# A change to a kernel

A Trainium2 kernel in raw Bass. Each change is traced through the code before it is run; then its result is given, and at the end why.

## The inputs

From the reference program:

~~~python
D_MODEL = 1024
BATCH = 1
SEQ = 512
DEPTH = 2
CHUNK = 64
N_META = 16
D_FF = 2816
N_BRANCH = 3
BRANCH_W = 512
RW_HEADS = 8
RW_HEAD = 64
RW_LORA_W = 64
RW_LORA_A = 64
RW_LORA_G = 128
RW_COLS = 3 * BRANCH_W + RW_LORA_W + RW_LORA_A + RW_LORA_G
RW_GN_EPS = 64e-5
ML_HEADS = 4
ML_HEAD = 128
ML_CONV = 4
ML_CHUNK = 64
ML_COLS = 4 * BRANCH_W + 2 * ML_HEADS
DSA_HEADS = 8
DSA_HEAD = 64
DSA_LATENT = 128
IDX_HEADS = 8
IDX_HEAD = 64
TOPK_MAX = 256
QBLOCK = 128
DSA_COLS = BRANCH_W + DSA_LATENT + IDX_HEADS * IDX_HEAD + IDX_HEAD + IDX_HEADS
GATE_COLS = N_BRANCH * D_MODEL
N_IN = RW_COLS + ML_COLS + DSA_COLS + GATE_COLS
NORM_EPS = 1e-6
kernel_name = "hybrid_rwkv7_mlstm_dsa_macaron_encoder"
_drawn_inputs = setup_inputs
def setup_inputs(seed: int = 0) -> dict:
    key = jax.random.key(seed)
    ks = iter(jax.random.split(key, 32))
    f32 = jnp.float32
    def nrm(shape, scale):
        return jax.random.normal(next(ks), shape, f32) * scale
    return {
        "x": nrm((BATCH, SEQ, D_MODEL), 1.0),
        "meta_tokens": nrm((N_META, D_MODEL), 1.0),
        "norm_gain": 1.0 + nrm((DEPTH, 6, D_MODEL), 0.02),
        "ffn_w_in": nrm((DEPTH, 2, D_MODEL, 2 * D_FF), D_MODEL ** -0.5),
        "ffn_w_out": nrm((DEPTH, 2, D_FF, D_MODEL), D_FF ** -0.5),
        "w_in": nrm((DEPTH, D_MODEL, N_IN), D_MODEL ** -0.5),
        "rw_mu": jax.random.uniform(next(ks), (DEPTH, RW_COLS), f32),
        "rw_w0": jnp.linspace(-6.5, -1.5, BRANCH_W, dtype=f32) + nrm((DEPTH, BRANCH_W), 0.1),
        "rw_w_up": nrm((DEPTH, RW_LORA_W, BRANCH_W), RW_LORA_W ** -0.5),
        "rw_a0": nrm((DEPTH, BRANCH_W), 0.1),
        "rw_a_up": nrm((DEPTH, RW_LORA_A, BRANCH_W), RW_LORA_A ** -0.5),
        "rw_g_up": nrm((DEPTH, RW_LORA_G, BRANCH_W), RW_LORA_G ** -0.5),
        "rw_k_k": 0.85 + nrm((DEPTH, BRANCH_W), 0.02),
        "rw_k_a": 1.0 + nrm((DEPTH, BRANCH_W), 0.02),
        "rw_r_k": nrm((DEPTH, RW_HEADS, RW_HEAD), 0.1),
        "rw_gn_gain": 1.0 + nrm((DEPTH, BRANCH_W), 0.02),
        "rw_gn_bias": nrm((DEPTH, BRANCH_W), 0.02),
        "ml_conv_w": nrm((DEPTH, ML_CONV, 2 * BRANCH_W), ML_CONV ** -0.5),
        "ml_conv_b": nrm((DEPTH, 2 * BRANCH_W), 0.02),
        "ml_i_bias": nrm((DEPTH, ML_HEADS), 0.1),
        "ml_f_bias": jnp.linspace(3.0, 6.0, ML_HEADS, dtype=f32) + nrm((DEPTH, ML_HEADS), 0.1),
        "ml_norm_gain": 1.0 + nrm((DEPTH, BRANCH_W), 0.02),
        "dsa_kv_norm": 1.0 + nrm((DEPTH, DSA_LATENT), 0.02),
        "dsa_w_uk": nrm((DEPTH, DSA_HEADS, DSA_HEAD, DSA_LATENT), DSA_HEAD ** -0.5),
        "dsa_w_uv": nrm((DEPTH, DSA_HEADS, DSA_LATENT, DSA_HEAD), DSA_LATENT ** -0.5),
        "w_branch": nrm((DEPTH, N_BRANCH, BRANCH_W, D_MODEL), BRANCH_W ** -0.5),
        "w_out": nrm((DEPTH, D_MODEL, D_MODEL), D_MODEL ** -0.5),
    }
def setup_inputs(seed=0):
    import zlib
    import numpy as np
    out = dict(_drawn_inputs(seed))
    spreads = {}
    factors = {'rw_k_k': 3.073,
     'rw_gn_gain': 2.938,
     'ml_conv_b': 2.812,
     'ml_i_bias': 64.0,
     'ml_norm_gain': 2.836,
     'dsa_kv_norm': 3.766}
    for name, (base, spread) in spreads.items():
        noise = np.random.default_rng([zlib.crc32(name.encode()), seed]).standard_normal(out[name].shape)
        drawn = base * np.exp(spread * noise) if base else spread * noise
        out[name] = __import__('jax').numpy.asarray(drawn.astype(out[name].dtype))
    for name, factor in factors.items():
        out[name] = (out[name] * factor).astype(out[name].dtype)
    return out
~~~

## The kernel

This version passes the check below. Parts that the changes do not touch are left out, as marked.

~~~python
import math
from contextlib import ExitStack
import numpy as np
import concourse.bass as bass
from concourse import mybir
F32 = mybir.dt.float32
F32R = mybir.dt.float32r
ALU = mybir.AluOpType
ACT = mybir.ActivationFunctionType
AX = mybir.AxisListType.X
ds = bass.ds
P = 128
D_MODEL, SEQ, N_META, DEPTH, D_FF = 1024, 512, 16, 2, 2816
T = SEQ + N_META
H2 = T // 2
KD = D_MODEL // P
# ... lines 17 to 33 left out
G_NORM, G_CONVW, G_CONVB, G_MU, G_W0, G_A0, G_KK, G_KA, G_RK, G_GG, G_GB, G_MLN, G_KVN = (
    0, 48, 80, 88, 102, 106, 110, 114, 118, 122, 126, 130, 134)
G_END = 135
# ... lines 37 to 41 left out
QT = [(0, N_META)] + [(N_META + P * j, P) for j in range(SEQ // P)]
ST_ = [(s, min(P, T - s)) for s in range(0, T, P)]
class Cut:
    def __init__(self, t0):
        self.t0 = t0
# ... lines 47 to 49 left out
    def of(self, ap):
        return ap[:, self.t0:T].rearrange("p (a n) -> p a n", a=self.a)
WHOLE, TOKENS = Cut(0), Cut(N_META)
# ... lines 53 to 66 left out
def build_program(nc, x, meta_tokens, norm_gain, ffn_w_in, ffn_w_out, w_in, rw_mu, rw_w0, rw_w_up,
# ... lines 68 to 71 left out
    with ctx:
# ... lines 73 to 77 left out
        def S(name):
            if name not in named:
                if len(named) == len(signals):
                    signals.append(sem(f"signal{len(signals)}"))
                named[name] = signals[len(named)]
            return named[name]
        def sb(stack, name, shape, dt=F32, side="left"):
            names[name] = names.get(name, 0) + 1
            return stack.enter_context(nc.sbuf_tensor(f"{name}_{names[name]}", shape, dt, side=side))
# ... lines 87 to 91 left out
        ssq = nc.alloc_sbuf_tensor_at("ssq", [P, 3, T], F32, offset=nc.sbuf_base - 3 * T * 4)
# ... lines 93 to 99 left out
        prm = sb(ctx, "prm", [P, G_END])
        rs = sb(ctx, "rs", [P, T])
# ... lines 102 to 104 left out
        act_evac, dve_evac = sem("act_evac"), sem("dve_evac")
# ... lines 106 to 140 left out
        class Params:
# ... lines 142 to 170 left out
            def out(self, v, bank):
                v.wait_ge(S("params_turned"), 1)
                nc.vector.tensor_copy(prm[:], bank[:, 0:G_END]).then_inc(S("params"), 1)
        def phase_start(st):
            xt = sb(st, "xt", [P, 5, D_MODEL])
            firstp = Params(st)
            with nc.Block() as block:
# ... lines 178 to 231 left out
                def _(v):
                    nc.vector.memset(fo[:], 0.0).then_inc(dve_own, 1)
                    nc.vector.memset(ssq[:], 0.0).then_inc(dve_own, 1)
# ... lines 235 to 240 left out
        class Lead:
# ... lines 242 to 248 left out
            def gain(self, k):
# ... lines 250 to 253 left out
            def scalar(self, act, between=None):
# ... lines 255 to 260 left out
                for k in range(KD):
                    act.wait_ge(S("h_new"), k + 1)
                    if self.later:
                        nc.scalar.activation(uh[:, k], h[:, k], ACT.Copy, scale=self.gain(k)).then_inc(S("u_high"), 1)
                    if k >= 2:
                        act.wait_ge(S("h_summed"), k - 1)
                    nc.scalar.activation(self.ring[k % 2], h[:, k], ACT.Square).then_inc(S("squares"), 1)
                    if between and self.later:
                        between(act, k)
                if self.later:
                    act.wait_ge(S("recip"), 2)
                    nc.scalar.activation(rs[:], rs[:], ACT.Sqrt).then_inc(S("rs"), 1)
                else:
                    self.root(act, 1)
                    for k in range(KD):
                        act.wait_ge(S("normed"), k + 1)
                        nc.scalar.activation(uh[:, k], self.ring[k % 4], ACT.Copy).then_inc(S("u_high"), 1)
                        if between:
                            between(act, k)
            def column_sums(self, src, first, last):
                for j, (t0, n) in enumerate(ST_):
                    ins = nc.tensor.matmul(self.sums[0:n, 64 * j:64 * j + 64], src[:, t0:t0 + n], ones[:, 0:64],
                                           start=first and j == 0, stop=last, skip_group_check=True)
                return ins
# ... lines 285 to 294 left out
            def tensor_post(self, pe):
                self.column_sums(ssq[:, 2], True, False)
                self.column_sums(ssq[:, 1], False, True).then_inc(S("summed"), 1)
# ... lines 298 to 300 left out
            def tensor_square(self, pe, k):
                pe.wait_ge(S("squares"), k + 1)
                if not self.later:
                    self.column_sums(self.ring[k % 2], k == 0, k == KD - 1).then_inc(S("h_summed"), 1)
# ... lines 305 to 310 left out
            def factor(self, v, own, x):
# ... lines 312 to 318 left out
            def vector(self, v):
# ... lines 320 to 325 left out
                def low(k):
                    v.wait_ge(S("u_high"), k + 1)
                    nc.vector.scalar_tensor_tensor(out=ul[:, k], in0=h[:, k], scalar=self.gain(k),
                                                   in1=uh[:, k].bitcast(F32), op0=ALU.mult, op1=ALU.subtract
                                                   ).then_inc(S("u_low"), 1)
                for k in range(KD):
                    own(nc.vector.tensor_tensor(fo[:, k], fo[:, k], self.spread, ALU.mult))
                    nc.vector.tensor_tensor(h[:, k], h[:, k], fo[:, k], ALU.add).then_inc(S("h_new"), 1)
# ... lines 334 to 340 left out
                if self.later:
                    own(nc.vector.tensor_scalar(halves(rs[:]), self.wide_sums, 1.0 / D_MODEL, EPS, ALU.mult, ALU.add))
                    v.sem_inc(S("sums_read"), 1)
                    nc.vector.reciprocal(rs[:], rs[:]).then_inc(S("recip"), 1)
# ... lines 345 to 347 left out
                def subtract(k):
# ... lines 349 to 372 left out
        class Out:
# ... lines 374 to 379 left out
            def put(self, act, m, ready):
                cut = self.cut
                ps = PS[:, 2 * (m % 4):2 * (m % 4) + cut.a, 0:cut.n]
                act.wait_ge(self.done, ready)
# ... lines 384 to 387 left out
                nc.scalar.activation(cut.of(ssq[:, m % 2]), ps, ACT.Square).then_inc(S("out_squares"), 1)
                nc.scalar.activation(cut.of(fo[:, m]), ps, ACT.Copy, scale=self.gs[:, m:m + 1]
                                     ).then_inc(S("out_put"), 1)
            def add(self, v):
                for m in range(1, KD - 1):
# ... lines 393 to 398 left out
                    nc.vector.tensor_tensor(ssq[:, 2, t], ssq[:, 2, t] if m > 1 else ssq[:, 0, t], ssq[:, m % 2, t],
                                            ALU.add).then_inc(S("added"), 1)
        def phase_ffn(hh, hl, l, which, pre, gain, cut):
            with ExitStack() as st:
# ... lines 403 to 416 left out
                with nc.Block() as block:
# ... lines 418 to 437 left out
                    def _(g):
                        def low(n, r, nk):
                            g.wait_ge(S("high"), n + 1)
                            g.sem_inc(S("pool_passed"), 1)
                            g.tensor_tensor(WL[:, r, 0:nk], W[:, r, 0:nk], WH[:, r, 0:nk].bitcast(F32), ALU.subtract
                                            ).then_inc(S("split"), 1)
# ... lines 444 to 457 left out
                        def tile(i, s):
                            pe.wait_ge(dve_evac, 4 * i + s + 1)
                            for q in range(2):
                                pe.wait_ge(S("split"), 8 * i + 2 * s + q + 1 + R)
                                for j in range(4):
                                    product(s, (2 * s + q) % R, j, 4 * q + j)
# ... lines 464 to 503 left out
                    def _(act):
                        def high(n, turn, r, nk):
# ... lines 506 to 508 left out
                            nc.scalar.activation(WH[:, r, 0:nk], W[:, r, 0:nk], ACT.Copy).then_inc(S("high"), 1)
                        def silu(i, j):
                            act.wait_ge(S("gate_out"), 2 * i + j + 1)
                            nc.scalar.activation(sg[:, j, cut.t0:T], sg[:, j, cut.t0:T], ACT.Silu).then_inc(act_evac, 1)
# ... lines 513 to 535 left out
                    def _(v):
                        lead.vector(v)
                        v.wait_ge(S("rs"), 1)
                        v.wait_ge(S("unit_done"), 2 * R)
                        with v.Fori(0, NI) as i:
                            for j in range(2):
# ... lines 542 to 552 left out
                                v.wait_ge(act_evac, 2 * i + j + 1)
# ... lines 554 to 559 left out
                                nc.vector.tensor_tensor(part(hl), of_hid, part(hh).bitcast(F32), ALU.subtract
# ... lines 561 to 563 left out
                        out.add(v)
                        if nextp:
                            v.wait_ge(S("gs"), 1)
                            nextp.out(v, PS[:, 0])
            clear()
# ... lines 569 to 581 stand in the diff
            made = lambda s, m: (s - 1) * KD + m - EARLY
            units = [("b", 0, m, 0) for m in range(KD)]
            for s in (1, 2):
                for m in range(KD):
                    if made(s, m) >= 0:
                        units += [("g", s, m, 0), ("g", s, m, 4)]
                    units += [("b", s, m, 0)]
            units += [("o", 0, m, k0) for m in range(KD) for k0 in (0, 4)]
            NU = len(units)
            at_unit = {u: i for i, u in enumerate(units)}
            gate_ps = lambda n: PS[:, 2 * (n % 2):2 * (n % 2) + cut.a, 0:cut.n]
            branch_ps = lambda q: PS[:, 4 + 2 * (q % 2):4 + 2 * (q % 2) + cut.a, 0:cut.n]
            NG = 2 * KD - EARLY
            done = S("unit_done")
            out = Out(st, gain, 1.0, done, cut)
            with nc.Block() as block:
# ... lines 598 to 609 left out
                def _(g):
                    for u in range(R, NU):
                        g.wait_ge(S("high"), u - R + 1)
                        g.tensor_tensor(WL[:, u % R], W[:, u % R], WH[:, u % R].bitcast(F32), ALU.subtract
                                        ).then_inc(S("split"), 1)
                @block.scalar
                def _(act):
                    def high(u):
# ... lines 618 to 635 stand in the diff
                        if u < KD:
                            nc.scalar.activation(gates[:, u, cut.t0:T], gates[:, u, cut.t0:T], ACT.Sigmoid).then_inc(S("first_gate"), 1)
                        elif u < KD + EARLY:
                            x = vg[:, u - KD, cut.t0:T]
                            nc.scalar.activation(x, x, ACT.Sigmoid).then_inc(S("first_gate"), 1)
                        if u < R:
                            continue
# ... lines 643 to 650 stand in the diff
                def _(pe):
                    for u, (kind, s, m, k0) in enumerate(units):
# ... lines 653 to 655 left out
                        if kind == "g":
                            if k0 == 0 and n >= 2:
                                pe.wait_ge(act_evac, n - 1)
                            dst, x, high_, low_, nk = gate_ps(n), k0, uh, ul, KD
# ... lines 660 to 666 stand in the diff
                                    pe.wait_ge(act_evac, NG - 1 + m)
                                elif m < 4:
                                    pe.wait_ge(S("multiplied"), 3 * KD - 3 + m)
                                else:
# ... lines 671 to 678 stand in the diff
                                half = cut.span(a)
                                last = exact(dst[:, a], WH[:, u % R, j], WL[:, u % R, j], high_[:, x + j, half],
                                             low_[:, x + j, half], x + j == 0, x + j == nk - 1)
                        last.then_inc(done, 1)
                    pe.wait_ge(S("out_put"), KD - 3)
                    for _ in range(7):
                        nc.tensor.matmul(PS[:, 0, 0:P], ones[:], ones[:], start=True, stop=True)
                @block.vector
# ... lines 687 to 704 stand in the diff
                            v.wait_ge(done, at_unit["b", s, m, 0] + 1)
                            if n >= 0:
# ... lines 707 to 717 stand in the diff
                    out.add(v)
        def phase_end(st):
# ... lines 720 to 745 left out
        def phase_rwkv(pj, pj_dsa, tok, y_of, l, st):
# ... lines 747 to 774 left out
            RAW = 4
# ... lines 776 to 785 left out
            with nc.Block() as block:
                @block.sync
                def _(sp):
                    for u in range(dense.RING):
                        dense.load(sp, u)
                    for dst, src in ((lora[0:64], rw_w_up), (lora[64:P], rw_a_up), (gup[:], rw_g_up)):
                        sp.dma_start(dst, src[ds(l, 1)].rearrange("a k n -> (a k) n")).then_inc(loaded, 16)
# ... lines 793 to 805 left out
                def _(v):
# ... lines 807 to 812 left out
                    v.wait_ge(S("rs"), 1)
                    def scaled(i):
                        v.wait_ge(S("d_unit"), max(4, dense.per * (i + 1)))
                        t, n = i - nrw, P if i - nrw < 9 else 80
                        if i < nrw:
                            if i >= RAW:
                                v.wait_ge(S("copied"), i - RAW + 1)
                            dst = raw[:, i % RAW]
                        else:
                            dst = pj_dsa[t][0:n]
# ... lines 823 to 844 left out
                    nc.vector.tensor_tensor(s1[:], s2[:], s1[:], ALU.subtract).then_inc(S("logs"), 1)
# ... lines 846 to 884 left out
                def _(act):
                    def sigmoid(i):
                        act.wait_ge(S("lora"), i + 1)
                        m = i % 4
                        dst, c = (s1[:, m], G_W0) if i < 4 else (a_[:, m], G_A0)
                        nc.scalar.activation(halves(dst), slot(i), ACT.Sigmoid, bias=col(c, m)
                                             ).then_inc(S("sigmoid"), 1)
                    def decay(dst, src, scale):
                        nc.scalar.activation(dst, src, ACT.Exp, scale=scale).then_inc(S("decays"), 1)
# ... lines 894 to 898 left out
                    def after(given):
# ... lines 900 to 913 left out
                    nc.scalar.activation(th[0:64], pj[0:64, T_WA], ACT.Tanh).then_inc(S("th"), 1)
# ... lines 915 to 933 left out
                    nc.scalar.activation(s4[:], kh, ACT.Square).then_inc(S("kappa_squares"), 1)
# ... lines 935 to 1029 left out
            with nc.Block() as block:
                @block.vector
                def _(v):
                    own = Chain(v, dve_own)
                    tt = nc.vector.tensor_tensor
                    def add_inputs(p, c):
# ... lines 1036 to 1038 left out
                        tt(state[:], sps, nn[:, c], ALU.add).then_inc(S("state"), 1)
                    nc.vector.memset(state[:], 0.0).then_inc(S("state"), 1)
                    for g in range(NG):
# ... lines 1042 to 1062 left out
                        tt(za[:], zps, zb[:], ALU.add).then_inc(S("powers"), 1)
                        v.wait_ge(S("last_factor"), g + 1)
                        tt(zb[:], zps, za[:], ALU.add).then_inc(S("inverse"), 1)
# ... lines 1066 to 1115 left out
                def _(p):
                    msk = pairmask[:].unsqueeze(1).broadcast_to([P, GC, 4, 64])
                    for g in range(NG):
# ... lines 1119 to 1129 left out
                        if g < KD:
                            if g:
                                p.wait_ge(S("u_low"), g)
                            p.tensor_tensor(normed[:], h[:, g], rs[:], ALU.mult).then_inc(S("u_scaled"), 1)
# ... lines 1134 to 1232 left out
            with nc.Block() as block:
# ... lines 1234 to 1237 left out
                def _(v):
# ... lines 1239 to 1257 left out
                    def gated(m):
                        v.wait_ge(S("joined"), m + 1)
                        v.wait_ge(S("gates"), m + 1)
                        stt(out=halves(y[:, m]), in0=halves(y[:, m]), scalar=col(G_GB, m), in1=pair(G_PAIR[m]),
                            op0=ALU.add, op1=ALU.mult).then_inc(S("gated"), 1)
                    bonus_terms(0)
                    for m in range(4):
                        v.wait_ge(S("sum_y"), m + 1)
                        stt(out=halves(y[:, m]), in0=pair(m), scalar=-1.0 / 64, in1=halves(y[:, m]),
                            op0=ALU.mult, op1=ALU.add).then_inc(S("centred"), 1)
# ... lines 1268 to 1285 left out
                def _(act):
                    for m in range(4):
                        act.wait_ge(S("centred"), m + 1)
                        nc.scalar.activation(s3[:, m], y[:, m], ACT.Square).then_inc(S("y_squares"), 1)
# ... lines 1290 to 1292 left out
                def _(pe):
# ... lines 1294 to 1316 left out
                    def gates(m):
# ... lines 1318 to 1340 left out
        class Dense:
# ... lines 1342 to 1372 left out
            def load(self, sp, u):
# ... lines 1374 to 1376 left out
                if u >= self.units:
                    sp.dma_start(self.W[:, r], self.ahead[u - self.units]).then_inc(landed[r], 16)
# ... lines 1379 to 1383 left out
            def high(self, act, u):
# ... lines 1385 to 1388 left out
                nc.scalar.activation(self.WH[:, r], self.W[:, r], ACT.Copy).then_inc(S("d_high"), 1)
            def low(self, g, u):
                r = u % self.RING
                g.wait_ge(S("d_high"), u + 1)
                g.tensor_tensor(self.WL[:, r], self.W[:, r], self.WH[:, r].bitcast(F32), ALU.subtract
                                ).then_inc(S("d_split"), 1)
# ... lines 1395 to 1429 left out
            def after(self, act, given, whole=True, upto=None):
# ... lines 1431 to 1439 left out
        def phase_dsa(pj, tok, of_ml, y_of, l, st):
# ... lines 1441 to 1476 left out
            with nc.Block() as block:
# ... lines 1478 to 1487 left out
                def _(pe):
# ... lines 1489 to 1510 left out
                    def turn(j, hd):
# ... lines 1512 to 1516 left out
                        for m in list(range(1, j + 1)) + [0]:
# ... lines 1518 to 1520 left out
                            dst = meta(j)[:, 0:n] if m == 0 else PS[0:kn, 4, (m - 1) * P:(m - 1) * P + n]
# ... lines 1522 to 1583 left out
                def _(act):
# ... lines 1585 to 1592 left out
                    def exponentials(j, hd):
                        n, nk = QT[j][1], sum(QT[j])
# ... lines 1595 to 1599 left out
                    def probabilities(j, hd):
                        n, nk = QT[j][1], sum(QT[j])
# ... lines 1602 to 1618 left out
                    def values_out(j, a):
                        t0, n = QT[j]
                        act.wait_ge(S("value_made"), j * H // 2 + a + 1)
                        nc.scalar.activation(y_of[2][:, a, t0:t0 + n], PS[:, 5, 0:n], ACT.Copy).then_inc(S("y"), 1)
                    nc.scalar.activation(sq, ckv, ACT.Square).then_inc(S("ckv_squares"), 1)
                    act.wait_ge(S("ckv_recip"), 1)
                    nc.scalar.activation(rs[:], rs[:], ACT.Sqrt).then_inc(S("ckv_rsqrt"), 1)
# ... lines 1626 to 1663 left out
                def _(v):
                    own = Chain(v, dve_own)
                    assert TOPK == 16 * H
                    def scores(j):
                        n, nk = QT[j][1], sum(QT[j])
# ... lines 1669 to 1680 left out
                    def select(j):
                        n, nk = QT[j][1], sum(QT[j])
# ... lines 1683 to 1686 left out
                    nc.vector.reciprocal(rs[:], rs[:]).then_inc(S("ckv_recip"), 1)
# ... lines 1688 to 1698 left out
                    for j, (t0, n) in enumerate(QT):
                        nk = t0 + n
# ... lines 1701 to 1717 left out
                        for hd in range(H):
# ... lines 1719 to 1725 left out
                            else:
                                own(nc.vector.reciprocal(stat[0:n, q, 3:4], stat[0:n, q, 2:3]))
                                nc.vector.tensor_scalar(lg[0:n, q, 0:nk], lg[0:n, q, 0:nk], stat[0:n, q, 3:4], None,
# ... lines 1729 to 1734 left out
                        if more:
                            nk1 = sum(QT[j + 1])
                            b1 = bias[:, (j + 1) % 2]
# ... lines 1738 to 1751 stand in the diff
            one4 = ones[0:4, 0:1].broadcast_to([4, T])
            ibf = sb(st, "ibf", [4, 2])
            at = sb(st, "at", [P, NS, 4])
            nmb = sb(st, "nmb", [P, H, T])
# ... lines 1756 to 1762 stand in the diff
            put = lambda act, t, ps: nc.scalar.activation(
                cut.of(gates[:, EARLY + t] if t < KD - EARLY else vg[:, t - (KD - EARLY)]), ps, ACT.Copy)
            dense = Dense(st, w_in[ds(l, 1)].rearrange("a (k p) n -> p (a k) n", p=P),
                          [((0, C_GATE + P * (EARLY + t), P),) for t in range(KD)], put, (6, 2, 6, 2, 6, 2, 6, 6), ring=ring, ahead=branch_blocks(l)[0:4], cut=cut)
# ... lines 1767 to 1771 left out
            SHIFT = 512 - P
            out_bank = lambda hd: 4 + 2 * (hd % 2)
            sums = lambda hd: PS[:, out_bank(hd), 64:64 + 4 * NS]
            hsums = lambda hd: PS[:, out_bank(hd), 128:128 + 4 * NS]
            shifted = lambda b: flat(b)[:, SHIFT:SHIFT + T]
# ... lines 1777 to 1782 left out
            with nc.Block() as block:
                @block.sync
                def _(sp):
                    for c, src in enumerate((ml_i_bias, ml_f_bias)):
                        sp.dma_start(ibf[:, c:c + 1], src[ds(l, 1)].rearrange("a h -> h a")).then_inc(loaded, 16)
                    for u in range(dense.all_units):
                        dense.load(sp, u)
                @block.tensor
                def _(pe):
                    def scores(e):
                        hd, i = steps[e]
                        s0, n = ST_[i]
                        if e >= 2:
                            pe.wait_ge(S("weighed"), e - 1)
# ... lines 1797 to 1804 stand in the diff
                        s0, n = ST_[i]
                        pe.wait_ge(S("weighed"), e + 1)
# ... lines 1807 to 1810 left out
                        for j0, j1 in spans(s0):
                            last = nc.tensor.matmul(
                                shifted(out_bank(hd))[:, j0:j1], vt[0:n, i, hd * P:(hd + 1) * P], ss[0:n, e % 2, j0:j1],
                                start=i == 0, stop=i == NS - 1 or j1 == P, skip_group_check=True)
                        last.then_inc(S("summed"), 1)
                    def column_sums(dst, src, hd, name):
                        for j, (t0, n) in enumerate(ST_):
                            last = nc.tensor.matmul(dst[0:n, 4 * j + hd:4 * j + hd + 1], src[:, t0:t0 + n],
                                                    ones[:, 0:1], start=True, stop=True, skip_group_check=True)
                        last.then_inc(S(name), 1)
                    def weight_sums(hd):
                        pe.wait_ge(S("weights"), NS * (hd + 1))
# ... lines 1823 to 1829 stand in the diff
                                             skip_group_check=True)
                    def spread_factor(hd):
                        pe.wait_ge(S("factor"), hd + 1)
# ... lines 1833 to 1901 left out
                def _(g):
                    own = Chain(g, pool_own)
# ... lines 1904 to 1926 stand in the diff
                        for c0, c1, b in ((0, 400, 0), (400, T, 1)):
                            last = nc.vector.tensor_scalar(dst[:, c0:c1], PS[0:4, 2 * g + b, 0:c1 - c0],
# ... lines 1929 to 1935 stand in the diff
                    own(nc.vector.tensor_tensor_scan(bsum, one4, gf[:], 0.0, ALU.mult, ALU.add))
                    own(nc.vector.tensor_tensor(tmp4, gi[:], bsum, ALU.subtract))
                    v.sem_inc(S("a"), 1)
                    own(nc.vector.tensor_tensor_scan(msum[:], tmp4, tmp4, 0.0, ALU.max, ALU.max))
                    own(nc.vector.tensor_tensor(bsum, bsum, msum[:], ALU.add))
# ... lines 1941 to 1946 left out
                        last = nc.vector.tensor_copy(at[0:n, j], PS[0:n, 0, 4 * j:4 * j + 4])
                    own(last)
# ... lines 1949 to 1957 stand in the diff
                        if e >= 3:
                            v.wait_ge(S("weighed"), e - 2)
                        if i == 0:
                            v.wait_ge(S("spread_out"), hd + 1)
                        diagonal = nc.vector.scalar_tensor_tensor(
                            out=dd[0:n, e % 3, s0:s0 + n], in0=nmb[0:n, hd, s0:s0 + n], scalar=at[0:n, i, hd:hd + 1],
                            in1=triangle[0:n, 0:n], op0=ALU.add, op1=ALU.min)
                        if s0 + n == T:
# ... lines 1966 to 1973 left out
                    def read_sums(hd):
                        v.wait_ge(S("weight_sums"), hd + 1)
                        v.wait_ge(S("h_sums"), hd + 1)
# ... lines 1977 to 1991 left out
                    def factor(hd):
                        r = rq[:, hd::4]
                        tt(r, r, den[:, hd::4], ALU.mult).then_inc(S("factor"), 1)
# ... lines 1995 to 2008 left out
                    for e, (hd, i) in enumerate(steps):
                        if e + 2 < len(steps):
                            decay(e + 2)
                        s0, n = ST_[i]
# ... lines 2013 to 2016 left out
                        nc.vector.scalar_tensor_tensor(
                            out=ss[0:n, e % 2, s0:T], in0=shifted(2 * (e % 2))[0:n, s0:T], scalar=P ** -0.5,
                            in1=dd[0:n, e % 3, s0:T], op0=ALU.mult, op1=ALU.mult).then_inc(S("weighed"), 1)
                        if i:
                            v.wait_ge(S("weighed"), e + 1)
                            v.wait_ge(S("weights"), e)
                            tt(weights[0:n, s0:T], weights[0:n, s0:T], ss[0:n, e % 2, s0:T], ALU.add
                               ).then_inc(S("weights"), 1)
# ... lines 2025 to 2036 left out
                    factor(H - 1)
# ... lines 2038 to 2040 left out
                def _(act):
                    own = Chain(act, act_own)
                    def v_out(j):
                        n = ST_[j][1]
                        act.wait_ge(S("v_turned"), j + 1)
# ... lines 2046 to 2053 stand in the diff
                    v_out(2)
                    v_out(3)
                    v_out(4)
# ... lines 2057 to 2061 left out
                    dense.after(act, 4)
                    nc.scalar.activation(pj[:, MO:MO + 4], pj[:, MO:MO + 4], ACT.Sigmoid).then_inc(S("o_gate"), 1)
# ... lines 2064 to 2068 left out
                    for hd in range(H):
                        act.wait_ge(S("spread"), hd + 1)
                        nc.scalar.activation(halves(nmb[:, hd]), pair(SPREAD[hd]), ACT.Copy).then_inc(S("spread_out"), 1)
                    dense.after(act, 20)
                    dense.after(act, 24)
                    for m in range(8):
                        dense.after(act, 24 + 4 * m)
                        silu(m)
                    dense.after(act, sum(START))
                    def sums_out(hd):
# ... lines 2079 to 2085 stand in the diff
                        nc.scalar.activation(r, r, ACT.Sqrt).then_inc(S("h_rsqrt"), 1)
                    for e, (hd, i) in enumerate(steps):
                        s0, n = ST_[i]
                        act.wait_ge(S("decay_log"), e + 1)
                        nc.scalar.activation(dd[0:n, e % 3, s0:T], dd[0:n, e % 3, s0:T], ACT.Exp
                                             ).then_inc(S("decay"), 1)
                        if i == 1:
                            if hd:
                                act.wait_ge(S("weight_sums"), hd)
                            act.wait_ge(S("weighed"), e)
                            nc.scalar.activation(weights[:], ss[:, (e - 1) % 2], ACT.Copy).then_inc(S("weights"), 1)
                            if hd:
# ... lines 2098 to 2103 stand in the diff
                    sums_out(H - 1)
                    root(H - 1, H, H)
        def run(phase, *args):
# ... lines 2107 to 2110 left out
        for l in range(DEPTH):
            after = WHOLE if l + 1 < DEPTH else TOKENS
# ... lines 2113 to 2118 left out
            with ExitStack() as outer:
                y_dsa = sb(outer, "y_dsa", [P, 4, T])
                y_of = (fo[:, 0:4], fo[:, 4:8], y_dsa[:])
                tok = sb(outer, "tok", [P, 5, 16], side="right")
                gates = sb(outer, "gates", [P, KD, T])
                with ExitStack() as late:
                    with ExitStack() as front:
                        kv = sb(front, "kv_dsa", [P, 2, T])
                        pj_dsa = ([gates[:, t] for t in range(4)] + [kv[:, 0]] + [gates[:, 4 + t] for t in range(4)] +
                                  [kv[:, 1]])
                        with ExitStack() as st:
                            pj = sb(st, "pj_rw", [P, 14, T])
                            phase_rwkv(pj, pj_dsa, tok, y_of, l, st)
# ... lines 2132 to 2146 stand in the diff
                    debug(nc, "y_dsa", y_dsa, l)
# ... lines 2148 to 2154 stand in the diff
        run(phase_end)
_INS = ["x", "meta_tokens", "norm_gain", "ffn_w_in", "ffn_w_out", "w_in", "rw_mu", "rw_w0", "rw_w_up", "rw_a0",
        "rw_a_up", "rw_g_up", "rw_k_k", "rw_k_a", "rw_r_k", "rw_gn_gain", "rw_gn_bias", "ml_conv_w", "ml_conv_b",
# ... lines 2158 to 2171 left out
~~~

## The check

Each version is built for the chip and then run in the instruction-level simulator with its race detector on. The run must end, and the outputs must be finite and agree with the reference within bounds. A version can fail by a data race, a semaphore race, a deadlock, NaN or inf, wrong values, a read of memory that it has not written, or a refusal by the build. The simulator fills memory that was never written with NaN and refuses most reads of bytes that still belong to an earlier tile.

## Change 1, to the kernel above

~~~diff
--- before.py
+++ after.py
@@ -569,13 +569,14 @@
         def branch_blocks(l):
             wb = w_branch[ds(l, 1)].rearrange("a g (k p) n -> p (a g k) n", p=P)
             return [wb[:, 0:4, m * P:(m + 1) * P] for m in range(KD)]
-        def phase_merge(gates, vg, y_of, mh, ml, ring, l, gain, cut, st):
+        def phase_merge(gates, vg, y0, y_of, mh, ml, ring, l, gain, cut, st):
             R = 4
             W, WH, WL = ring
             yh = sb(st, "y_high", [P, 4, T], F32R)
             yl = sb(st, "y_low", [P, 4, T], F32R)
             part = sb(st, "part", [P, 2, T])
-            gt = sb(st, "gt", [P, 4, T])
+            high_of = (y0[0], yh, y0[0])
+            low_of = (y0[1], yl, y0[1])
             wv = w_in[ds(l, 1)].rearrange("a (k p) n -> p (a k) n", p=P)
             wo = w_out[ds(l, 1)].rearrange("a (k p) n -> p (a k) n", p=P)
             wb = w_branch[ds(l, 1)].rearrange("a g (k p) n -> p (a g k) n", p=P)
@@ -618,18 +619,16 @@
                         act.wait_ge(landed[u % R], 16 * (u // R))
                         act.wait_ge(done, u - R + 1)
                         nc.scalar.activation(WH[:, u % R], W[:, u % R], ACT.Copy).then_inc(S("high"), 1)
-                    def y_high(s):
-                        if s:
-                            act.wait_ge(done, at_unit["b", s - 1, KD - 1, 0] + 1)
-                        for k in range(4):
-                            nc.scalar.activation(yh[:, k, cut.t0:T], y_of[s][:, k, cut.t0:T], ACT.Copy).then_inc(S("y_high"), 1)
+                    def y_high(s, k):
+                        if s == 2:
+                            act.wait_ge(done, at_unit["b", 0, KD - 1, 0] + 1)
+                        nc.scalar.activation(high_of[s][:, k, cut.t0:T], y_of[s][:, k, cut.t0:T], ACT.Copy
+                                             ).then_inc(S("y_high"), 1)
                     def gate(s, m):
                         n = made(s, m)
                         act.wait_ge(done, at_unit["g", s, m, 4] + 1)
-                        if n >= 4:
-                            act.wait_ge(S("multiplied"), s * KD + m - 3)
-                        nc.scalar.activation(cut.of(gt[:, n % 4]), gate_ps(n), ACT.Sigmoid).then_inc(act_evac, 1)
-                    y_high(0)
+                        act.wait_ge(S("multiplied"), s * KD + m - 3)
+                        nc.scalar.activation(cut.of(vg[:, n % 4]), gate_ps(n), ACT.Sigmoid).then_inc(act_evac, 1)
                     for u in range(NU + R):
                         if R <= u < NU:
                             high(u)
@@ -643,8 +642,8 @@
                         kind, s, m, k0 = units[u - R]
                         if kind == "g" and k0:
                             gate(s, m)
-                        if kind == "b" and m == KD - 1 and s < 2:
-                            y_high(s + 1)
+                        if kind == "b" and s < 2 and m < 4:
+                            y_high(s + 1, m)
                         if kind == "o" and k0:
                             out.put(act, m, u - R + 1)
                 @block.tensor
@@ -660,7 +659,7 @@
                         elif kind == "b":
                             if q >= 2:
                                 pe.wait_ge(S("multiplied"), q - 1)
-                            dst, x, high_, low_, nk = branch_ps(q), 0, yh, yl, 4
+                            dst, x, high_, low_, nk = branch_ps(q), 0, high_of[s], low_of[s], 4
                         else:
                             if k0 == 0:
                                 if m < 2:
@@ -671,8 +670,8 @@
                                     pe.wait_ge(S("out_put"), m - 3)
                             dst, x, high_, low_, nk = PS[:, 2 * (m % 4):2 * (m % 4) + cut.a, 0:cut.n], k0, mh, ml, KD
                         for j in range(4):
-                            if kind == "b" and m == 0:
-                                pe.wait_ge(S("y_low"), 4 * s + j + 1)
+                            if kind == "b" and s and m == 0:
+                                pe.wait_ge(S("y_low"), 4 * (s - 1) + j + 1)
                             if kind == "o" and m == 0:
                                 pe.wait_ge(S("mixture"), k0 + j + 1)
                             for a in range(cut.a):
@@ -687,18 +686,18 @@
                 def _(v):
                     own = Chain(v, dve_own)
                     tt = nc.vector.tensor_tensor
-                    def y_low(s):
-                        for k in range(4):
-                            v.wait_ge(S("y_high"), 4 * s + k + 1)
-                            tt(yl[:, k, cut.t0:T], y_of[s][:, k, cut.t0:T], yh[:, k, cut.t0:T].bitcast(F32), ALU.subtract).then_inc(S("y_low"), 1)
-                    y_low(0)
+                    def y_low(s, k):
+                        v.wait_ge(S("y_high"), 4 * (s - 1) + k + 1)
+                        tt(low_of[s][:, k, cut.t0:T], y_of[s][:, k, cut.t0:T], high_of[s][:, k, cut.t0:T].bitcast(F32),
+                           ALU.subtract).then_inc(S("y_low"), 1)
                     out.gains(v)
                     for m in range(KD):
                         v.wait_ge(done, at_unit["b", 0, m, 0] + 1)
                         v.wait_ge(S("first_gate"), m + 1)
                         tt(cut.of(gates[:, m]), branch_ps(m), cut.of(gates[:, m]), ALU.mult).then_inc(S("multiplied"), 1)
+                        if 1 <= m < 5:
+                            y_low(1, m - 1)
                     for s in (1, 2):
-                        y_low(s)
                         for m in range(KD):
                             n, q = made(s, m), s * KD + m
                             x = gates[:, m, cut.t0:T]
@@ -707,11 +706,13 @@
                                 v.wait_ge(act_evac, n + 1)
                             else:
                                 v.wait_ge(S("first_gate"), KD + m + 1)
-                            factor = gt[:, n % 4] if n >= 0 else vg[:, m]
+                            factor = vg[:, m % 4]
                             tt(cut.of(part[:, q % 2]), branch_ps(q), cut.of(factor), ALU.mult
                                ).then_inc(S("multiplied"), 1)
                             v.wait_ge(S("multiplied"), q + 1)
                             own(tt(x, x, part[:, q % 2, cut.t0:T], ALU.add))
+                            if s == 1 and 1 <= m < 5:
+                                y_low(2, m - 1)
                             if s == 2:
                                 own(nc.vector.tensor_copy(mh[:, m, cut.t0:T], x))
                                 tt(ml[:, m, cut.t0:T], x, mh[:, m, cut.t0:T].bitcast(F32), ALU.subtract).then_inc(S("mixture"), 1)
@@ -1738,14 +1739,14 @@
                             own(nc.vector.tensor_scalar(b1[:, 0:nk1], score[:, 0:nk1], TAKEN, NEG,
                                                         ALU.not_equal, ALU.mult))
                             own(nc.vector.memset(b1[0:64, nk1 - 64:nk1], NEG))
-        def phase_mlstm(pj, vg, tok, gates, y_of, ring, l, cut, st):
+        def phase_mlstm(pj, vg, tok, gates, y_of, y0, ring, l, cut, st):
             H = 4
-            MQ, MK, MO = 0, 4, 8
+            MO = 8
             NS = len(ST_)
-            cv = sb(st, "cv", [P, 8, T])
+            cv0 = sb(st, "cv0", [P, T])
             vt = sb(st, "vt", [P, NS, BW])
             msum = sb(st, "msum", [4, T])
-            weights = sb(st, "weights", [P, T])
+            weights = rs[:]
             triangle = sb(st, "triangle", [P, P])
             dd = sb(st, "dd", [P, 3, T])
             gi, gf = weights[0:4], dd[0:4, 2]
@@ -1756,7 +1757,9 @@
             ss = sb(st, "ss", [P, 2, T])
             tmp4, bsum = nmb[0:4, H - 1], ss[0:4, 1]
             den, floor = (sb(st, n, [P, 4 * len(ST_)]) for n in ("den", "floor"))
-            hq = cv[:, MQ:MQ + 4]
+            tile = lambda m: m // 2 + 4 * (m % 2)
+            convolved = lambda m: pj[:, m - 1] if m else cv0[:]
+            hq = lambda hd: convolved(2 * hd)
             rq = sb(st, "ml_rq", [P, 4 * len(ST_)])
             flat = lambda b: PS[:, b:b + 2].rearrange("p a n -> p (a n)")
             hy = y_of[1]
@@ -1797,8 +1800,8 @@
                         if i == 0:
                             pe.wait_ge(S("silu"), 2 * hd + 2)
                         for j0, j1 in spans(s0):
-                            last = nc.tensor.matmul(shifted(2 * (e % 2))[0:n, j0:j1], cv[:, MK + hd, s0:s0 + n],
-                                                    cv[:, MQ + hd, j0:j1], start=True, stop=True)
+                            last = nc.tensor.matmul(shifted(2 * (e % 2))[0:n, j0:j1], convolved(2 * hd + 1)[:, s0:s0 + n],
+                                                    convolved(2 * hd)[:, j0:j1], start=True, stop=True)
                         last.then_inc(S("scores"), 1)
                     def values(e):
                         hd, i = steps[e]
@@ -1823,7 +1826,7 @@
                         column_sums(sums(hd), weights, hd, "weight_sums")
                     def square_sums(hd):
                         pe.wait_ge(S("h_squares"), hd + 1)
-                        column_sums(hsums(hd), hq[:, hd], hd, "h_sums")
+                        column_sums(hsums(hd), hq(hd), hd, "h_sums")
                     def occupy(bank, count):
                         for _ in range(count):
                             nc.tensor.matmul(PS[:, bank, 2 * P:3 * P], ones[:], ones[:], start=True, stop=True,
@@ -1904,23 +1907,30 @@
                     own(g.memset(triangle[:], 0.0))
                     g.affine_select(out=triangle[:], in_=triangle[:], compare_op=ALU.is_ge, fill=NEG, base=0,
                                     pattern=[[1, P]], channel_multiplier=-1).then_inc(S("triangle"), 1)
-                    for u in range(dense.all_units):
+                    for u in range(dense.units):
+                        dense.low(g, u)
+                    for k in range(4):
+                        g.wait_ge(S("y_high"), k + 1)
+                        g.tensor_tensor(y0[1][:, k, cut.t0:T], y_of[0][:, k, cut.t0:T],
+                                        y0[0][:, k, cut.t0:T].bitcast(F32), ALU.subtract)
+                    for u in range(dense.units, dense.all_units):
                         dense.low(g, u)
                 @block.vector
                 def _(v):
                     own = Chain(v, dve_own)
                     tt = nc.vector.tensor_tensor
                     def convolve(m):
+                        w, dst = tile(m), convolved(m)
                         own(nc.vector.tensor_scalar(
-                            cv[:, m], pj[:, m], prm[:, G_CONVW + 24 + m:G_CONVW + 25 + m],
-                            prm[:, G_CONVB + m:G_CONVB + m + 1], ALU.mult, ALU.add))
+                            dst, pj[:, m], prm[:, G_CONVW + 24 + w:G_CONVW + 25 + w],
+                            prm[:, G_CONVB + w:G_CONVB + w + 1], ALU.mult, ALU.add))
                         for back in (1, 2, 3):
-                            c = G_CONVW + 8 * (3 - back) + m
+                            c = G_CONVW + 8 * (3 - back) + w
                             own(nc.vector.scalar_tensor_tensor(
-                                out=cv[:, m, back:T], in0=pj[:, m, 0:T - back], scalar=prm[:, c:c + 1],
-                                in1=cv[:, m, back:T], op0=ALU.mult, op1=ALU.add))
+                                out=dst[:, back:T], in0=pj[:, m, 0:T - back], scalar=prm[:, c:c + 1],
+                                in1=dst[:, back:T], op0=ALU.mult, op1=ALU.add))
                         v.sem_inc(S("convolved"), 1)
-                    convolve(MQ)
+                    convolve(0)
                     v.wait_ge(loaded, 32)
                     v.wait_ge(S("gates_turned"), 1)
                     for g, dst in ((1, gf), (0, gi)):
@@ -1929,7 +1939,7 @@
                                                            ibf[:, g:g + 1], None, ALU.add)
                         own(last)
                         v.sem_inc(S("gates_in"), 1)
-                    convolve(MK)
+                    convolve(1)
                     v.wait_ge(S("softplus"), 1)
                     own(nc.vector.tensor_scalar(gf[:], gf[:], 0.0, None, ALU.min))
                     own(nc.vector.tensor_tensor(gf[:], gf[:], msum[:], ALU.subtract))
@@ -1949,9 +1959,8 @@
                     v.sem_inc(S("a_out"), 1)
                     for t in (den, floor, rq):
                         own(nc.vector.memset(t[:], 1.0))
-                    for hd in range(1, H):
-                        convolve(MQ + hd)
-                        convolve(MK + hd)
+                    for m in range(2, 2 * H):
+                        convolve(m)
                     def decay(e):
                         hd, i = steps[e]
                         s0, n = ST_[i]
@@ -2046,8 +2055,7 @@
                         nc.scalar.activation(vt[0:n, j], PS[0:n, 4 + j % 2, :], ACT.Copy).then_inc(S("v_out"), 1)
                     def silu(m):
                         act.wait_ge(S("convolved"), m + 1)
-                        at_ = (MQ, MK)[m % 2] + m // 2
-                        nc.scalar.activation(cv[:, at_], cv[:, at_], ACT.Silu).then_inc(S("silu"), 1)
+                        nc.scalar.activation(convolved(m), convolved(m), ACT.Silu).then_inc(S("silu"), 1)
                     v_out(0)
                     v_out(1)
                     dense.after(act, 0)
@@ -2079,7 +2087,7 @@
                         act.wait_ge(S("summed"), NS * (hd + 1))
                         nc.scalar.activation(hy[:, hd], shifted(out_bank(hd)), ACT.Copy).then_inc(S("sums_out"), 1)
                         act.wait_ge(S("sums_out"), hd + 1)
-                        nc.scalar.activation(hq[:, hd], hy[:, hd], ACT.Square).then_inc(S("h_squares"), 1)
+                        nc.scalar.activation(hq(hd), hy[:, hd], ACT.Square).then_inc(S("h_squares"), 1)
                     def root(first, last, count):
                         act.wait_ge(S("h_recip"), count)
                         r = rq[:].rearrange("p (j h) -> p j h", h=H)[:, :, first:last]
@@ -2098,6 +2106,9 @@
                                 sums_out(hd - 1)
                         if e:
                             dense.after(act, given[e - 1], upto=dense.units)
+                        if hd == 2 and i < 4:
+                            nc.scalar.activation(y0[0][:, i, cut.t0:T], y_of[0][:, i, cut.t0:T], ACT.Copy
+                                                 ).then_inc(S("y_high"), 1)
                     root(0, H - 1, H - 1)
                     dense.after(act, KD * dense.tiles)
                     act.wait_ge(S("weight_sums"), H)
@@ -2132,15 +2143,17 @@
                             clear()
                         vg = sb(outer, "vg", [P, EARLY, T], side="right")
                         pj_ml = sb(late, "pj_ml", [P, 12, T], side="right")
-                        of_ml = ([pj_ml[:, t] for t in range(8)] + [vg[:, t] for t in range(4)] +
+                        of_ml = ([pj_ml[:, 2 * t] for t in range(4)] + [pj_ml[:, 2 * t + 1] for t in range(4)] +
+                                 [vg[:, t] for t in range(4)] +
                                  [pj_ml[:, 8 + t] for t in range(4)])
                         with ExitStack() as st:
                             phase_dsa(pj_dsa, tok, of_ml, y_of, l, st)
                         clear()
                     ring = tuple(sb(outer, n, [P, 4, 4, P], dt)
                                  for n, dt in (("W", F32), ("W_high", F32R), ("W_low", F32R)))
+                    y0 = tuple(sb(outer, n, [P, 4, T], F32R) for n in ("y0_high", "y0_low"))
                     with ExitStack() as st:
-                        phase_mlstm(pj_ml, vg, tok, gates, y_of, ring, l, after, st)
+                        phase_mlstm(pj_ml, vg, tok, gates, y_of, y0, ring, l, after, st)
                     clear()
                 if debug is not None:
                     debug(nc, "fo", fo, l)
@@ -2148,7 +2161,7 @@
                 mh = sb(outer, "mixed_high", [P, KD, T], F32R)
                 ml = sb(outer, "mixed_low", [P, KD, T], F32R)
                 with ExitStack() as st:
-                    phase_merge(gates, vg, y_of, mh, ml, ring, l, G_NORM + 3 * KD, after, st)
+                    phase_merge(gates, vg, y0, y_of, mh, ml, ring, l, G_NORM + 3 * KD, after, st)
                 clear()
             ffn(1, G_NORM + 5 * KD, after)
         run(phase_post_norm)
~~~

### Trace

1. Hunks in order.
   - Merge head: `gt` is dropped, `y0` is a new argument, and `high_of`/`low_of` select y0, yh/yl, y0.
   - ACT in merge: `y_high(s, k)` runs per tile, and `gate` writes `vg[:, n % 4]` after an unconditional `multiplied` wait.
   - ACT loop: `y_high(s + 1, m)` follows b-units with m < 4.
   - PE: operands are selected by s, and the `y_low` wait becomes 4(s-1)+j+1 for s > 0.
   - DVE: `y_low` is spread over the loops, and the factor is `vg[:, m % 4]`.
   - mLSTM: `cv` becomes `cv0` plus tiles of `pj`, `weights` becomes `rs[:]`, and `hq` becomes a function.
   - Pool and ACT in mLSTM produce `y0`.
   - Driver: `of_ml` is interleaved and `y0` is allocated in `outer`.

2. Is `vg[:, n % 4]` the tile that DVE reads as `vg[:, m % 4]`? The mLSTM `put` sends 8 tiles starting at EARLY, the first KD-EARLY to `gates` and the rest to `vg[:, 0..EARLY-1]`. The driver uses `vg[:, t]` for t up to 3, so EARLY is at least 4; its definition is left out. The old `factor` used `vg[:, m]` exactly for m < EARLY in s=1. With EARLY = 4, n = 8(s-1)+m-4, so n % 4 = m % 4. With 8 the congruence holds too.

3. Is an old factor overwritten early? Taking EARLY = 4, gate(1,4), n=0, writes vg 0. Its last reader is q=8, which raises `multiplied` to 9, and the wait is 8+4-3 = 9. Gate(1,7) waits for 12, with reader q=11. Gate(2,0), n=4, waits for 13, with reader q=12, which used vg 0. Gate(2,7) waits for 20, with reader q=19. Each is the exact count. The in-place sigmoid of vg m is issued earlier on ACT and DVE waits for `first_gate` KD+m+1 before that read, so the sigmoid is ordered before the rewrite.

4. Can the earlier gate wait lock the engines? Units 0-7 are b(0,·), 8-11 are b(1,0..3), 12 and 13 are g(1,4), and 14 is b(1,4). Gate(1,4) is reached at u=17, after high(17). It needs q=8 on DVE, which needs unit 8 done and `first_gate` 9, given at u=8. Unit 8 needs `y_low` 1..4. None of these comes after u=17 on ACT, so the gate is released.

5. `y_high`/`y_low` for s=1. ACT issues y_high(1,k) at u-R=k, that is u=4..7, after high(u), which needs done >= k+1. Unit k needs `multiplied` >= k-1. DVE does y_low(1,k) after q=k+1 and waits for `y_high` k+1. For k=0, DVE has finished q=0 and q=1; ACT needs only unit 0. For k=3, DVE is past q=4; ACT needs unit 3. This progresses. `yh` has no earlier user within the phase, so the missing wait leaves nothing to overwrite.

6. The same for s=2, which reuses y0. y_high(2,k) waits done >= 8, so every b(0,·) matmul that reads y0 has finished. DVE writes `y0[1]` after `y_high` 5+k, and it has itself waited for unit 7. Its place is after q=9+k; ACT reaches y_high(2,k) at u=12+k, needing done >= 9+k, a unit whose bank wait is `multiplied` >= 7+k. For k=3, DVE stands at (1,4) and first needs `act_evac` 1 from u=17, while y_high(2,3) was issued at u=15. No cycle is left. PE waits 4(s-1)+j+1, which is 1..4 and then 5..8, matching eight `y_low` increments.

7. `fo` holds y_of[0] and y_of[1], and `out.put` overwrites it. Its o-units follow `mixture`, which follows branch units that waited on `y_low`, so the DVE reads of fo are complete. The ACT reads precede on that queue and were awaited by DVE through `y_high`.

8. Who writes y0 before b(0,0)? In mLSTM, ACT writes tile i at hd=2, i=0..3: four increments of `y_high`, from fo[:, 0:4]; hy there is fo[:, 4:8], so nothing printed touches the source. Pool waits k+1 and subtracts into `y0[1]`. Pool does the dense.units lows first; those need only `d_high` values that ACT supplies, and no printed line waits for the y0 lows, so a late Pool holds nothing. The ahead lows come behind them and serve the merge.

9. Pool's four subtractions carry no increment. Does PE in the merge see them? The phase's Block ends and `clear()` runs before the merge; the body of `clear` is left out. The ring's ahead `WL` tiles cross the same boundary from Pool to PE. Pool operands are all SBUF at partition 0, with F32R output as in `dense.low`. The boundary carries the order, as far as the printed lines show.

10. Convolution in place. Interleaved `of_ml` puts q of head t at pj 2t and k at 2t+1, and `tile(m)` = m//2+4(m%2) gives weight tiles 0,4,1,5,2,6,3,7, the old pairs. convolve(m) reads pj m and writes pj m-1. At m=1 it writes pj 0, read last by convolve(0), whose operations all pass through `own`. At m=7 it writes pj 6; pj 8..11 stay with the output gate. silu(m) touches pj m-1 while convolve(m+1) writes pj m and reads pj m+1: disjoint. Silu indices and `convolved` counts agree.

11. PE reads `convolved(2hd)` and `convolved(2hd+1)` after `silu` 2hd+2. For hd=1 these are pj 1 and pj 2; convolve(4) writes pj 3. The square into hq(hd) follows `summed` 5(hd+1), hence the scores of that head.

12. Is `rs` free? phase_dsa overwrites it with the ckv root, so it no longer carries the norm factor; the mLSTM `put` is a plain Copy without `rs`; the later Lead writes `rs` before its Sqrt. Shape [P, T] F32 equals the old tile, and slices of an access pattern work as `gf` already does. Uses in left-out mLSTM lines cannot be checked.

13. Space. mLSTM: cv 16896 becomes cv0 2112 and weights' 2112 goes, so -16896; y0 adds 2·8448 = 16896; net 0 bytes. Merge: +16896-8448 = +8448. Its printed tiles, mh and ml 33792, yh and yl 16896, part 4224, make 54912, against mLSTM's pj_ml 25344 + cv0 2112 + vt 10240 + msum 2112 + triangle 512 + dd 6336 + nmb 8448 + ss 4224 = 59328 on the same outer base. The unprinted Out buffers would have to exceed about 4 KiB.

14. Cut: in the last layer y0 is written and read only from t0, with PE using `cut.span(a)`. No unwritten column is read.

15. Nothing found leads to a failure. The riskiest new access is the reuse of y0 for s=2 while PE may still read it for s=0; `act.wait_ge(done, at_unit["b", 0, KD - 1, 0] + 1)` closes it. What remains uncertain is the unseen use of `rs` and the unincremented Pool subtractions. The forecast is a pass.

Verdict before the run: it passes the check (chance of passing: 82 in 100).

### Result

The version passed the check. It also gave the right result on a Trainium2 chip.

## Why change 1 passed

A near version failed with a data race:

~~~text
RaceCondition: Single-core race (core 0)
READ(u_low_1) without proper synchronization with prior op WRITE(ssq_49) which is Activation instruction #808, but this READ is only synchronized with Activation instructions through #806.
Prior Instruction I-13332 : ACT Activation wait:S[signal0]>=20 out=[dt.float32@ssq_49_set+528:[[1584, 128], [1, 528]]] in=[dt.float32@PS_set:[[4096, 128], [512, 2], [1, 264]], 0, 1, 0] func=ActivationFunctionType.Sigmoid  update:S[act_evac]++1
[cut]
~~~

From that version to this one:

~~~diff
--- before.py
+++ after.py
@@ -576,6 +576,4 @@
             yl = sb(st, "y_low", [P, 4, T], F32R)
             part = sb(st, "part", [P, 2, T])
-            gt = sb(st, "gt", [P, 2, T])
-            gate_at = (gt[:, 0], gt[:, 1], ssq[:, 1], ssq[:, 2])
             high_of = (y0[0], yh, y0[0])
             low_of = (y0[1], yl, y0[1])
@@ -630,7 +628,6 @@
                         n = made(s, m)
                         act.wait_ge(done, at_unit["g", s, m, 4] + 1)
-                        if n >= 4:
-                            act.wait_ge(S("multiplied"), s * KD + m - 3)
-                        nc.scalar.activation(cut.of(gate_at[n % 4]), gate_ps(n), ACT.Sigmoid).then_inc(act_evac, 1)
+                        act.wait_ge(S("multiplied"), s * KD + m - 3)
+                        nc.scalar.activation(cut.of(vg[:, n % 4]), gate_ps(n), ACT.Sigmoid).then_inc(act_evac, 1)
                     for u in range(NU + R):
                         if R <= u < NU:
@@ -710,5 +707,5 @@
                             else:
                                 v.wait_ge(S("first_gate"), KD + m + 1)
-                            factor = gate_at[n % 4] if n >= 0 else vg[:, m]
+                            factor = vg[:, m % 4]
                             tt(cut.of(part[:, q % 2]), branch_ps(q), cut.of(factor), ALU.mult
                                ).then_inc(S("multiplied"), 1)
~~~

The easiest place to break was the destination of the late gates. The line `nc.scalar.activation(cut.of(vg[:, n % 4]), gate_ps(n), ACT.Sigmoid)` writes `vg`, whose first gates DVE reads as `vg[:, m % 4]`. `act.wait_ge(S("multiplied"), s * KD + m - 3)` orders each rewrite behind its last reader: gate(1,4) waits for 9, and q=8 supplies the ninth increment.

The near version sent two of four slots to `ssq[:, 1]` and `ssq[:, 2]`. By the code, `ssq` is placed at `offset=nc.sbuf_base - 3 * T * 4`, over bytes already allocated; the message names that earlier tensor as `u_low_1`. The flagged write starts at element 528, which is `ssq[:, 1]`, and waits for 20. That fits gate(1,6), n=2, after unit 19 with EARLY 4. Later "g" units still take `ul` as `low_`, so the reader is likely a TensorE matmul; the message does not name it. A wait on finished units protects no later unit.

The rule comes from code and message: scratch laid over an operand is free only after that operand's last reader. `vg` is a separate tile, and no "g" unit reads it. In both the original and the passing version the printed merge writes `ssq` only from `out.put`, each call after its "o" unit, and from `out.add`, which sums the squares that `out.put` wrote; every "g" unit comes before the "o" units.

The trace in hindsight. The forecast was right. Steps 2 and 3 decided it: they show that the gate slot equals the reader's slot and that the `multiplied` counts 9, 12, 13 and 20 are exact. The trace never considered `ssq` lying over `u_low`, and the passing change did not need it. Steps 2 and 3 assumed EARLY = 4; the near message fits that. Step 9 rested on the left-out `clear()`, step 12 on unseen uses of `rs`, step 13 on unprinted Out buffers. The pass shows that the build fits and the simulator found no race in those places; the chip gave the right result too.

To carry over. When a change moves a scratch buffer onto existing storage to save space, list every tensor sharing those bytes, including one placed by an explicit offset, and find the wait behind the last reader of each.
